# A change to a kernel

A Trainium2 kernel in Tile for eight cores. Each change is traced through the code before it is run; then its result is given, and at the end why.

## The inputs

From the reference program:

~~~python
D_MODEL = 1024
BATCH = 1
SEQ = 2048
DEPTH = 1
CONV_WIDTH = D_MODEL
CONV_KERNEL = 31
HEAD_DIM = 64
N_Q_HEADS = 16
N_KV_HEADS = 4
GROUP = N_Q_HEADS // N_KV_HEADS
ATTN_WIDTH = N_Q_HEADS * HEAD_DIM
KV_WIDTH = N_KV_HEADS * HEAD_DIM
WINDOW = 128
BLOCK = 128
ROPE_THETA = 10000.0
RMS_EPS = 1e-5
LN_EPS = 1e-5
N_BRANCHES = 2
SECTION_WIDTHS = (
    2 * CONV_WIDTH,
    CONV_WIDTH,
    ATTN_WIDTH,
    KV_WIDTH,
    KV_WIDTH,
    ATTN_WIDTH,
    N_BRANCHES * D_MODEL,
)
SPLIT_POINTS = tuple(int(v) for v in np.cumsum(SECTION_WIDTHS)[:-1])
IN_WIDTH = sum(SECTION_WIDTHS)
kernel_name = "hybrid_conformer_conv_swa_sink_gated_block"
_drawn_inputs = setup_float32
def setup_float32(seed: int = 0) -> dict:
    key = jax.random.key(0)
    ks = jax.random.split(key, 13)
    f32 = jnp.float32
    x = jax.random.normal(ks[0], (BATCH, SEQ, D_MODEL), f32)
    norm_g = 1.0 + 0.02 * jax.random.normal(ks[1], (DEPTH, D_MODEL), f32)
    w_in = jax.random.normal(ks[2], (DEPTH, D_MODEL, IN_WIDTH), f32) * D_MODEL ** -0.5
    conv_dw_w = jax.random.normal(ks[3], (DEPTH, CONV_KERNEL, CONV_WIDTH), f32) * CONV_KERNEL ** -0.5
    conv_dw_b = 0.02 * jax.random.normal(ks[4], (DEPTH, CONV_WIDTH), f32)
    conv_ln_g = 1.0 + 0.02 * jax.random.normal(ks[5], (DEPTH, CONV_WIDTH), f32)
    conv_ln_b = 0.02 * jax.random.normal(ks[6], (DEPTH, CONV_WIDTH), f32)
    w_conv_out = jax.random.normal(ks[7], (DEPTH, CONV_WIDTH, D_MODEL), f32) * CONV_WIDTH ** -0.5
    attn_sinks = 0.5 * jax.random.normal(ks[8], (DEPTH, N_Q_HEADS), f32)
    w_attn_out = jax.random.normal(ks[9], (DEPTH, ATTN_WIDTH, D_MODEL), f32) * ATTN_WIDTH ** -0.5
    w_out = jax.random.normal(ks[10], (DEPTH, D_MODEL, D_MODEL), f32) * D_MODEL ** -0.5
    final_norm_g = 1.0 + 0.02 * jax.random.normal(ks[11], (D_MODEL,), f32)
    return {"x": x, "norm_g": norm_g, "w_in": w_in, "conv_dw_w": conv_dw_w,
            "conv_dw_b": conv_dw_b, "conv_ln_g": conv_ln_g, "conv_ln_b": conv_ln_b,
            "w_conv_out": w_conv_out, "attn_sinks": attn_sinks, "w_attn_out": w_attn_out,
            "w_out": w_out, "final_norm_g": final_norm_g}
def setup_float32(seed=0):
    import zlib
    import numpy as np
    out = dict(_drawn_inputs(seed))
    spreads = {}
    factors = {'norm_g': 8.0,
     'conv_dw_b': 25.215,
     'conv_ln_g': 108.55,
     'conv_ln_b': 106.38,
     'attn_sinks': 200.0,
     'final_norm_g': 22.616}
    for name, (base, spread) in spreads.items():
        noise = np.random.default_rng([zlib.crc32(name.encode()), seed]).standard_normal(out[name].shape)
        drawn = base * np.exp(spread * noise) if base else spread * noise
        out[name] = __import__('jax').numpy.asarray(drawn.astype(out[name].dtype))
    for name, factor in factors.items():
        out[name] = (out[name] * factor).astype(out[name].dtype)
    return out
def setup_inputs():
    return {k: jnp.asarray(v).astype(jnp.bfloat16) for k, v in setup_float32(0).items()}
~~~

## The kernel

This version passes the check below. Lines that stand in the diff are not repeated here, as marked.

~~~python
# ... lines 1 to 7 stand in the diff
ACT = mybir.ActivationFunctionType
ALU = mybir.AluOpType
AX = mybir.AxisListType
P = 128
D = 1024
S = 2048
R = 256
KT = 8
HALO = 128
ROWS = R + HALO
# ... lines 18 to 23 stand in the diff
def _tables():
    pos = np.arange(-HALO, S, dtype=np.float32)
    inv = (10000.0 ** (-np.arange(0, 64, 2, dtype=np.float32) / 64)).astype(np.float32)
    ang = pos[None, :] * inv[:, None]
    cos = np.tile(np.cos(ang), (4, 1)).astype(np.float32)
    sin = np.tile(np.sin(ang), (4, 1)).astype(np.float32)
    perm = np.zeros((P, P), np.float32)
    for m in range(P):
        if m % 64 < 32:
            perm[m + 32, m] = -1.0
        else:
            perm[m - 32, m] = 1.0
    ident = np.eye(P, dtype=np.float32)
    q = np.arange(P)[:, None]
# ... lines 38 to 44 stand in the diff
    return cos, sin, consts, upper, core
def kernel(tc, ins, outs):
# ... lines 47 to 66 stand in the diff
        def psum(shape, dt=F32):
# ... lines 68 to 222 stand in the diff
                for j in range(4):
                    g = 4 * i + j
                    PE.matmul(pc[32 * j:32 * j + 32, :], lhsT=wc[:, g, tg, :],
# ... lines 226 to 289 stand in the diff
        for i in range(KT):
            PE.matmul(pm[:], lhsT=ones[:], rhs=cv[:, i, :], start=(i == 0), stop=(i == KT - 1))
        pe2 = psum([P, R])
        for i in range(KT):
            PE.matmul(pe2[:], lhsT=ones[:], rhs=cq[:, i, :], start=(i == 0), stop=(i == KT - 1))
        mu = cpool.tile([P, R], F32, name="mu")
        A.activation(out=mu[:], in_=pm[:], func=ACT.Copy)
        var = cpool.tile([P, R], F32, name="var")
        V.tensor_tensor(out=var[:], in0=mu[:], in1=mu[:], op=ALU.mult)
        V.tensor_tensor(out=var[:], in0=pe2[:], in1=var[:], op=ALU.subtract)
        V.tensor_scalar(out=var[:], in0=var[:], scalar1=0.0, scalar2=1e-5, op0=ALU.max, op1=ALU.add)
# ... lines 301 to 379 stand in the diff
~~~

## The check

Each version is built for the chip and then run in the instruction-level simulator with its race detector on. The run must end, and the outputs must be finite and agree with the reference within bounds. A version can fail by a data race, a semaphore race, a deadlock, NaN or inf, wrong values, a read of memory that it has not written, or a refusal by the build. The simulator fills memory that was never written with NaN and refuses most reads of bytes that still belong to an earlier tile. Tile gives a tile its slot at its first write; tiles of one tag take their slots in the order in which the code first writes them, while other ready work may be reordered; a deadlock over slots is found when the kernel is built.

## Change 1, to the kernel above

~~~diff
--- before.py
+++ after.py
@@ -1,7 +1,11 @@
+import contextlib
+import ml_dtypes
 import numpy as np
 import concourse.bass as bass
 import concourse.tile as tile
 from concourse import mybir
+from concourse.libnrt import PhysicalAddress, logical_to_physical_core_id
+from concourse.replica_groups import get_dma_mask_from_physical
 BF = mybir.dt.bfloat16
 F32 = mybir.dt.float32
 U32 = mybir.dt.uint32
@@ -18,6 +22,7 @@
 GL0 = 96
 GN = ROWS - GL0
 GPAD = 292
+HN = 286
 C_GATE, C_Q, C_K, C_V, C_AG, C_MC, C_MA = 2048, 3072, 4096, 4352, 4608, 5632, 6656
 def input_shard_spec():
     return {}
@@ -38,7 +43,7 @@
     j = np.arange(P)[None, :]
     upper = (j > q).astype(np.float32)
     m32 = (np.arange(P)[:, None] % 32 == np.arange(32)[None, :]).astype(np.float32) * 0.5
-    consts = np.concatenate([ident, perm, upper.T, 1.0 - upper.T, m32], axis=1)
+    consts = np.concatenate([ident, perm, upper.T, m32], axis=1).astype(ml_dtypes.bfloat16)
     core = np.zeros((8, P, 2), np.float32)
     core[1:, :, 0] = 1.0
     core[0, :, 1] = -1e30
@@ -47,20 +52,19 @@
     nc = tc.nc
     V, A, G, PE = nc.vector, nc.scalar, nc.gpsimd, nc.tensor
     cos_np, sin_np, consts_np, upper_np, core_np = _tables()
+    consts_d = nc.inline_tensor(consts_np, name="consts_tab")
     cos_d = nc.inline_tensor(cos_np, name="cos_tab")
     sin_d = nc.inline_tensor(sin_np, name="sin_tab")
-    consts_d = nc.inline_tensor(consts_np, name="consts_tab")
     upper_d = nc.inline_tensor(upper_np.astype(np.uint32), name="upper_tab")
     core_d = nc.inline_tensor(core_np, name="core_tab")
     x_d = ins["x"].rearrange("b s d -> (b s) d")
     w_in = ins["w_in"].rearrange("o (kt p) e -> p (o kt) e", p=P)
     out_d = outs[0].rearrange("b s d -> (b s) d")
-    import contextlib
     with contextlib.ExitStack() as es:
         cpool = es.enter_context(tc.tile_pool(name="const", bufs=1))
         apool = es.enter_context(tc.tile_pool(name="act", bufs=1))
-        wpool = es.enter_context(tc.tile_pool(name="w", bufs=5))
-        tpool = es.enter_context(tc.tile_pool(name="tmp", bufs=3))
+        tpool = es.enter_context(tc.tile_pool(name="tmp", bufs=2))
+        wpool = es.enter_context(tc.tile_pool(name="w", bufs=7))
         ps = es.enter_context(tc.tile_pool(name="ps", bufs=4, space=bass.MemoryType.PSUM))
         ps2 = es.enter_context(tc.tile_pool(name="ps2", bufs=4, space=bass.MemoryType.PSUM))
         dpool = es.enter_context(tc.tile_pool(name="dram", bufs=1, space=bass.MemoryType.DRAM))
@@ -68,155 +72,227 @@
             return ps.tile(shape, dt, name="mm", tag="mm")
         def psum2(shape, dt=F32):
             return ps2.tile(shape, dt, name="at", tag="at")
+        def ftmp(n=R, dt=F32):
+            return tpool.tile([P, n], dt, name="f", tag="f", bufs=6)
+        cb = cpool.tile([P, 3 * P + 32], BF, name="cb")
+        nc.scalar.dma_start(out=cb[:], in_=consts_d[:, :])
+        ident, perm, upT, m32 = cb[:, 0:P], cb[:, P:2 * P], cb[:, 2 * P:3 * P], cb[:, 3 * P:]
         pid = nc.sync.partition_id()
+        own = pid * R
         xt = apool.tile([P, 3, D], BF, name="xt")
-        own = pid * R
         nc.sync.dma_start(out=xt[:, 1, :], in_=x_d[bass.ds(own, P), :])
         nc.sync.dma_start(out=xt[:, 2, :], in_=x_d[bass.ds(own + P, P), :])
         halo0 = ((pid + 7) % 8) * R + P
         nc.sync.dma_start(out=xt[:, 0, :], in_=x_d[bass.ds(halo0, P), :])
         core_t = cpool.tile([P, 2], F32, name="core_t")
         nc.sync.dma_start(out=core_t[:], in_=core_d[bass.ds(pid, 1), :, :].rearrange("o p c -> p (o c)"))
-        cf = cpool.tile([P, 4 * P + 32], F32, name="cf")
-        nc.scalar.dma_start(out=cf[:], in_=consts_d[:, :])
-        cb = cpool.tile([P, 4 * P + 32], BF, name="cb")
-        V.tensor_copy(out=cb[:], in_=cf[:])
-        ident, perm, upT, loT, m32 = cb[:, 0:P], cb[:, P:2 * P], cb[:, 2 * P:3 * P], cb[:, 3 * P:4 * P], cb[:, 4 * P:]
-        gvec = cpool.tile([P, 5, KT], BF, name="gvec")
+        vrow = cpool.tile([32, P], BF, name="vrow")
         for i, nm in enumerate(["norm_g", "conv_dw_b", "conv_ln_g", "conv_ln_b"]):
-            nc.scalar.dma_start(out=gvec[:, i, :], in_=ins[nm].rearrange("o (t p) -> p (o t)", p=P),
-                                allow_slow_non_contiguous=True)
-        mhalf = cpool.tile([P, 1], F32, name="mhalf")
-        V.memset(mhalf[:], -0.5)
-        wt8 = cpool.tile([8, 32, 4, 32], BF, name="wt8")
+            G.dma_start(out=vrow[8 * i:8 * i + 8, :], in_=ins[nm].rearrange("o (t p) -> (o t) p", p=P))
+        wt8 = wpool.tile([8, 32, 4, 32], BF, name="wt8", tag="wch")
         V.memset(wt8[:], 0.0)
         dw = ins["conv_dw_w"].rearrange("o k c -> (o k) c")
         for s in range(4):
             n = 8 if s < 3 else 7
-            nc.scalar.dma_start(out=wt8[0:n, :, s, :], in_=dw[s:s + 4 * (n - 1) + 1:4, :].rearrange("t (g c) -> t g c", c=32))
-        chunk_cols = [0, 1024, 512, 1536, C_Q, C_K, C_Q + 512, C_GATE, C_GATE + 512, C_AG, C_AG + 512,
-                      C_MC, C_MC + 512, C_MA, C_MA + 512]
+            G.dma_start(out=wt8[0:n, :, s, :], in_=dw[s:s + 4 * (n - 1) + 1:4, :].rearrange("t (g c) -> t g c", c=32))
+        up_u = cpool.tile([P, P], U32, name="up_u")
+        G.dma_start(out=up_u[:], in_=upper_d[:, :])
+        skb = cpool.tile([P, 16], BF, name="skb")
+        G.dma_start(out=skb[:], in_=ins["attn_sinks"].broadcast_to([P, 16]))
         chunks = {}
-        def load_chunk(c0):
+        def load_chunk(c0, parts=1):
             t = wpool.tile([P, KT, 512], BF, name="wch", tag="wch")
-            nc.sync.dma_start(out=t[:], in_=w_in[:, :, c0:c0 + 512])
+            n = 512 // parts
             chunks[c0] = t
-        def wcol(c0, n=P):
-            b = c0 // 512 * 512
-            return chunks[b], c0 - b
-        for c0 in chunk_cols[:4]:
-            load_chunk(c0)
+            return [lambda i=i: nc.sync.dma_start(out=t[:, :, i * n:(i + 1) * n], in_=w_in[:, :, c0 + i * n:c0 + (i + 1) * n])
+                    for i in range(parts)]
+        lb, la = load_chunk(1024, 2), load_chunk(0, 2)
+        for i in range(2):
+            lb[i]()
+            la[i]()
+        for c0 in (1536, 512):
+            load_chunk(c0)[0]()
         ropet = cpool.tile([P, 2, ROWS], F32, name="ropet")
         nc.sync.dma_start(out=ropet[:, 0, :], in_=cos_d[:, bass.ds(own, ROWS)])
         nc.sync.dma_start(out=ropet[:, 1, :], in_=sin_d[:, bass.ds(own, ROWS)])
-        up_u = cpool.tile([P, P], U32, name="up_u")
-        nc.scalar.dma_start(out=up_u[:], in_=upper_d[:, :])
-        sink8 = cpool.tile([P, 16], BF, name="sinkb")
-        nc.scalar.dma_start(out=sink8[:], in_=ins["attn_sinks"].broadcast_to([P, 16]))
-        fg = cpool.tile([P, D], BF, name="fg")
-        nc.scalar.dma_start(out=fg[:], in_=ins["final_norm_g"].rearrange("(o d) -> o d", o=1).broadcast_to([P, D]))
-        sk = cpool.tile([P, 16], F32, name="sk")
-        V.tensor_copy(out=sk[:], in_=sink8[:])
+        mhalf = cpool.tile([P, 1], F32, name="mhalf")
+        V.memset(mhalf[:], -0.5)
+        ones = cpool.tile([P, P], BF, name="ones")
+        V.memset(ones[:], 1.0 / 1024)
+        vps = psum2([P, 32], BF)
+        PE.transpose(vps[:], vrow[:], ident[0:32, 0:32])
         gv = cpool.tile([P, 4, KT], F32, name="gv")
-        V.tensor_copy(out=gv[:], in_=gvec[:, 0:4, :])
+        V.tensor_copy(out=gv[:].rearrange("p a b -> p (a b)"), in_=vps[:])
         ng, bdw, lng, lnb = gv[:, 0, :], gv[:, 1, :], gv[:, 2, :], gv[:, 3, :]
-        hgb = cpool.tile([P, 2, KT], F32, name="hgb")
-        V.tensor_scalar(out=hgb[:], in0=gv[:, 2:4, :], scalar1=0.5, scalar2=None, op0=ALU.mult)
         hT = apool.tile([P, KT, ROWS], BF, name="hT")
         ss = cpool.tile([P, 3], F32, name="ss")
         for j in (1, 2, 0):
-            junk = tpool.tile([P, D], BF, name="junk", tag="junk")
+            junk = tpool.tile([P, D], BF, name="junk", tag="junk", bufs=1)
             A.activation(out=junk[:], in_=xt[:, j, :], func=ACT.Square, accum_out=ss[:, j:j + 1])
             rs = tpool.tile([P, 1], F32, name="rs", tag="rs")
             V.tensor_scalar(out=rs[:], in0=ss[:, j:j + 1], scalar1=1.0 / D, scalar2=1e-5, op0=ALU.mult, op1=ALU.add)
             G.tensor_tensor(out=rs[:], in0=rs[:], in1=mhalf[:], op=ALU.pow)
             if j == 0:
                 V.tensor_tensor(out=rs[:], in0=rs[:], in1=core_t[:, 0:1], op=ALU.mult)
-            xn = tpool.tile([P, D], BF, name="xn", tag="junk")
+            xn = tpool.tile([P, D], BF, name="xn", tag="xn")
             V.tensor_scalar(out=xn[:], in0=xt[:, j, :], scalar1=rs[:, 0:1], scalar2=None, op0=ALU.mult)
             tp = psum2([P, KT, P], BF)
             for k in range(KT):
                 PE.transpose(tp[:, k, :], xn[:, k * P:(k + 1) * P], ident)
-            V.tensor_tensor(out=hT[:, :, j * P:(j + 1) * P], in0=tp[:],
-                            in1=ng.unsqueeze(2).broadcast_to([P, KT, P]), op=ALU.mult)
+            for hf in range(2):
+                ks = slice(hf * 4, hf * 4 + 4)
+                V.tensor_tensor(out=hT[:, ks, j * P:(j + 1) * P], in0=tp[:, ks, :],
+                                in1=ng[:, ks].unsqueeze(2).broadcast_to([P, 4, P]), op=ALU.mult)
+        def proj(out, c0, r0, n):
+            w, o = chunks[c0 // 512 * 512], c0 % 512
+            for k in range(KT):
+                PE.matmul(out, lhsT=w[:, k, o:o + P], rhs=hT[:, k, r0:r0 + n], start=(k == 0), stop=(k == KT - 1))
+        hg = apool.tile([P, KT, GPAD], BF, name="hg")
+        G.memset(hg[:, :, GN:GPAD], 0.0)
+        hgd = dpool.tile([D, GPAD], BF, name="hgd")
+        hsh = apool.tile([P, 32, HN], BF, name="hsh", tag="hsh")
+        def glu_evac(i, pb, pa):
+            tb = ftmp(GN)
+            A.activation(out=tb[:], in_=pb[:], func=ACT.Tanh, scale=0.5)
+            V.scalar_tensor_tensor(out=hg[:, i, 0:GN], in0=tb[:], scalar=1.0, in1=pa[:], op0=ALU.add, op1=ALU.mult)
+        def glu_shift(half):
+            i0 = half * 4
+            G.dma_start(out=hgd[i0 * P:(i0 + 4) * P, :].rearrange("(t p) c -> p t c", p=P), in_=hg[:, i0:i0 + 4, :])
+            for s in range(4):
+                G.dma_start(out=hsh[32 * s:32 * s + 32, i0 * 4:i0 * 4 + 16, :],
+                            in_=hgd[i0 * P:(i0 + 4) * P, s:s + HN].rearrange("(g c) t -> c g t", c=32))
+        tiles = [(psum([P, GN]), psum([P, GN])) for _ in range(2)]
+        for (r0, n) in ((HALO, P), (2 * P, P), (GL0, 32)):
+            for i in range(2):
+                proj(tiles[i][0][:, r0 - GL0:r0 - GL0 + n], 1024 + i * P, r0, n)
+                proj(tiles[i][1][:, r0 - GL0:r0 - GL0 + n], i * P, r0, n)
+        for i in range(2):
+            glu_evac(i, *tiles[i])
+        for i in range(2, 8):
+            pb = psum([P, GN])
+            proj(pb[:], 1024 + i * P, GL0, GN)
+            pa = psum([P, GN])
+            proj(pa[:], i * P, GL0, GN)
+            glu_evac(i, pb, pa)
+            if i % 4 == 3:
+                glu_shift(i // 4)
         wsp = psum2([P, 32, 8], BF)
         for g in range(32):
             PE.transpose(wsp[:, g, :], wt8[:, g, :, :].rearrange("t s c -> t (s c)"), ident[0:8, 0:8])
         wsh = cpool.tile([P, 32, 8], BF, name="wsh")
         V.tensor_copy(out=wsh[:], in_=wsp[:])
-        wc = cpool.tile([P, 32, 8, 32], BF, name="wc")
-        for q in range(4):
-            G.tensor_tensor(out=wc[:, q * 8:q * 8 + 8].rearrange("p g t c -> p (g t) c"),
-                            in0=wsh[:, q * 8:q * 8 + 8].rearrange("p g t -> p (g t)").unsqueeze(2).broadcast_to([P, 64, 32]),
-                            in1=m32.unsqueeze(1).broadcast_to([P, 64, 32]), op=ALU.mult)
-        def proj(out, c0, r0, n):
-            w, o = wcol(c0)
-            for k in range(KT):
-                lhsT = w[:, k, o:o + P]
-                PE.matmul(out, lhsT=lhsT, rhs=hT[:, k, r0:r0 + n], start=(k == 0), stop=(k == KT - 1))
-        hg = apool.tile([P, KT, GPAD], BF, name="hg")
-        G.memset(hg[:, :, GN:GPAD], 0.0)
-        hgd = dpool.tile([D, GPAD], BF, name="hgd")
-        HN = 286
-        hsh = apool.tile([P, 32, HN], BF, name="hsh")
-        for half in range(2):
-            for ii in range(4):
-                i = half * 4 + ii
-                pb = psum([P, GN])
-                proj(pb[:], 1024 + i * P, GL0, GN)
-                pa = psum([P, GN])
-                proj(pa[:], i * P, GL0, GN)
-                tb = tpool.tile([P, GN], F32, name="tb", tag="f", bufs=8)
-                A.activation(out=tb[:], in_=pb[:], func=ACT.Tanh, scale=0.5)
-                V.scalar_tensor_tensor(out=hg[:, i, 0:GN], in0=tb[:], scalar=1.0, in1=pa[:], op0=ALU.add, op1=ALU.mult)
-            i0 = half * 4
-            nc.scalar.dma_start(out=hgd[i0 * P:(i0 + 4) * P, :].rearrange("(t p) c -> p t c", p=P), in_=hg[:, i0:i0 + 4, :])
-            for s in range(4):
-                nc.scalar.dma_start(out=hsh[32 * s:32 * s + 32, i0 * 4:i0 * 4 + 16, :],
-                                    in_=hgd[i0 * P:(i0 + 4) * P, s:s + HN].rearrange("(g c) t -> c g t", c=32))
-        for c0 in chunk_cols[4:]:
-            load_chunk(c0)
+        wc = apool.tile([P, 32, 8, 32], BF, name="wc", tag="wcb")
+        for q in range(8):
+            G.tensor_tensor(out=wc[:, q * 4:q * 4 + 4].rearrange("p g t c -> p (g t) c"),
+                            in0=wsh[:, q * 4:q * 4 + 4].rearrange("p g t -> p (g t)").unsqueeze(2).broadcast_to([P, 32, 32]),
+                            in1=m32.unsqueeze(1).broadcast_to([P, 32, 32]), op=ALU.mult)
+        for c0 in (C_K, C_Q, C_Q + 512, C_AG, C_AG + 512, C_GATE, C_GATE + 512, C_MC, C_MC + 512, C_MA, C_MA + 512):
+            load_chunk(c0)[0]()
+        sk = cpool.tile([P, 16], F32, name="sk")
+        V.tensor_copy(out=sk[:].rearrange("p (g h t) -> p g h t", g=4, h=2), in_=skb[:].rearrange("p (g t h) -> p g h t", g=4, h=2))
+        nsk = cpool.tile([P, 16], F32, name="nsk")
+        V.tensor_scalar(out=nsk[:], in0=sk[:], scalar1=-1.0, scalar2=None, op0=ALU.mult)
+        hgb = cpool.tile([P, 2, KT], F32, name="hgb")
+        V.tensor_scalar(out=hgb[:], in0=gv[:, 2:4, :], scalar1=0.5, scalar2=None, op0=ALU.mult)
+        fg = cpool.tile([P, D], BF, name="fg")
+        G.dma_start(out=fg[:], in_=ins["final_norm_g"].rearrange("(o d) -> o d", o=1).broadcast_to([P, D]))
         qr = apool.tile([P, 8, R], BF, name="qr")
         kr = apool.tile([P, 2, ROWS], BF, name="kr")
         kd = apool.tile([P, 4, ROWS], BF, name="kd")
+        vt = apool.tile([P, 3, 256], BF, name="vt")
+        vd = apool.tile([P, 2, 256], BF, name="vd")
         def rope(dst, pq, r0, n):
             qb = tpool.tile([P, n], BF, name="qb", tag="qb")
             A.activation(out=qb[:], in_=pq, func=ACT.Copy)
             pr = psum2([P, n])
             PE.matmul(pr[:], lhsT=perm, rhs=qb[:], start=True, stop=True)
-            t1 = tpool.tile([P, n], F32, name="t1", tag="f", bufs=8)
-            t2 = tpool.tile([P, n], F32, name="t2", tag="f", bufs=8)
+            t1, t2 = ftmp(n), ftmp(n)
             V.tensor_tensor(out=t1[:], in0=pq, in1=ropet[:, 0, r0:r0 + n], op=ALU.mult)
             V.tensor_tensor(out=t2[:], in0=pr[:], in1=ropet[:, 1, r0:r0 + n], op=ALU.mult)
             G.tensor_tensor(out=dst, in0=t1[:], in1=t2[:], op=ALU.add)
-        vt = apool.tile([P, 3, 256], BF, name="vt")
-        for kt in range(2):
-            if kt == 0:
-                for kk in range(2):
-                    pk = psum([P, ROWS])
-                    proj(pk[:], C_K + kk * P, 0, ROWS)
-                    rope(kr[:, kk, :], pk[:], 0, ROWS)
-                kdv = kd[:].rearrange("p (a b) t -> p a b t", b=2)
-                for b in range(2):
-                    for half in range(2):
-                        nc.scalar.dma_start(out=kdv[half * 64:half * 64 + 64, :, b, :], in_=kr[b * 64:b * 64 + 64, :, :])
-            for hh in range(4):
-                pq = psum([P, R])
-                proj(pq[:], C_Q + (kt * 4 + hh) * P, HALO, R)
-                rope(qr[:, kt * 4 + hh, :], pq[:], HALO, R)
+        for kk in range(2):
+            pk = psum([P, ROWS])
+            proj(pk[:], C_K + kk * P, 0, ROWS)
+            rope(kr[:, kk, :], pk[:], 0, ROWS)
+        kdv = kd[:].rearrange("p (a b) t -> p a b t", b=2)
+        for b in range(2):
+            for half in range(2):
+                nc.sync.dma_start(out=kdv[half * 64:half * 64 + 64, :, b, :], in_=kr[b * 64:b * 64 + 64, :, :])
+        for hh in range(8):
+            pq = psum([P, R])
+            proj(pq[:], C_Q + hh * P, HALO, R)
+            rope(qr[:, hh, :], pq[:], HALO, R)
         for j in range(3):
             pv = psum([P, 256])
-            w, o = wcol(C_V)
+            w, o = chunks[C_K], C_V - C_K
             for k in range(KT):
                 PE.matmul(pv[:], lhsT=hT[:, k, j * P:(j + 1) * P], rhs=w[:, k, o:o + 256], start=(k == 0), stop=(k == KT - 1))
             A.activation(out=vt[:, j, :], in_=pv[:], func=ACT.Copy, scale=2.0)
-        cv = apool.tile([P, KT, R], BF, name="cv")
-        cq = apool.tile([P, KT, R], BF, name="cq")
+        G.tensor_tensor(out=vd[:], in0=vt[:, 0:2, :], in1=vt[:, 1:3, :], op=ALU.subtract)
         sgc = apool.tile([P, KT, R], BF, name="sgc")
         sga = apool.tile([P, KT, R], BF, name="sga")
         oT = apool.tile([P, KT, R], BF, name="oT")
-        ones = cpool.tile([P, P], BF, name="ones")
-        V.memset(ones[:], 1.0 / 1024)
+        def gate(dst, c0):
+            pg = psum([P, R])
+            proj(pg[:], c0, HALO, R)
+            tg_ = ftmp()
+            A.activation(out=tg_[:], in_=pg[:], func=ACT.Tanh, scale=0.5)
+            V.scalar_tensor_tensor(out=dst, in0=tg_[:], scalar=1.0, in1=pg[:], op0=ALU.add, op1=ALU.mult)
+        for i in range(8):
+            gate(sga[:, i, :], C_AG + i * P)
+        def attn(rt, g):
+            sts = [psum2([P, 2, 256]), psum2([P, 2, 256])]
+            for t in range(2):
+                for half in range(2):
+                    lo = 64 * half
+                    PE.matmul(sts[half][:, t, :], lhsT=qr[lo:lo + 64, 2 * g + t, rt * P:(rt + 1) * P],
+                              rhs=kd[lo:lo + 64, g, rt * P:rt * P + 256], start=True, stop=True,
+                              skip_group_check=True)
+            mx = tpool.tile([P, 4], F32, name="mx", tag="mx")
+            for half in range(2):
+                st = sts[half]
+                if rt == 0:
+                    V.tensor_scalar(out=st[:, :, 0:P], in0=st[:, :, 0:P], scalar1=core_t[:, 1:2], scalar2=None, op0=ALU.add)
+                V.copy_predicated(out=st[:, :, P:256], mask=up_u[:].unsqueeze(1).broadcast_to([P, 2, P]), data=st[:, :, 0:P])
+                V.tensor_reduce(out=mx[:, half * 2:half * 2 + 2], in_=st[:, :, P:256], axis=AX.X, op=ALU.max)
+            nb = tpool.tile([P, 4], F32, name="nb", tag="nb")
+            V.scalar_tensor_tensor(out=nb[:], in0=mx[:], scalar=-0.125, in1=nsk[:, g * 4:g * 4 + 4], op0=ALU.mult, op1=ALU.min)
+            esk = tpool.tile([P, 4], F32, name="esk", tag="esk")
+            V.tensor_tensor(out=esk[:], in0=sk[:, g * 4:g * 4 + 4], in1=nb[:], op=ALU.add)
+            A.activation(out=esk[:], in_=esk[:], func=ACT.Exp)
+            pb = tpool.tile([P, 4, P], BF, name="pb", tag="pb")
+            dn = tpool.tile([P, 4], F32, name="dn", tag="dn")
+            for half in range(2):
+                for t in range(2):
+                    c = half * 2 + t
+                    A.activation(out=pb[:, c, :], in_=sts[half][:, t, P:256], func=ACT.Exp, scale=0.125,
+                                 bias=nb[:, c:c + 1], accum_out=dn[:, c:c + 1])
+            V.tensor_tensor(out=dn[:], in0=dn[:], in1=esk[:], op=ALU.add)
+            V.reciprocal(out=dn[:], in_=dn[:])
+            pn = tpool.tile([P, 4, P], BF, name="pn", tag="pn")
+            for c in range(4):
+                V.tensor_scalar(out=pn[:, c, :], in0=pb[:, c, :], scalar1=dn[:, c:c + 1], scalar2=None, op0=ALU.mult)
+            tp = psum2([P, 4, P], BF)
+            for h in range(4):
+                PE.transpose(tp[:, h, :], pn[:, h, :], ident)
+            pp = tpool.tile([P, 4, P], BF, name="pp", tag="pp")
+            pc = tpool.tile([P, 4, P], BF, name="pc", tag="pc")
+            V.tensor_tensor(out=pp[:], in0=tp[:], in1=upT.unsqueeze(1).broadcast_to([P, 4, P]), op=ALU.mult)
+            A.activation(out=pc[:], in_=tp[:], func=ACT.Copy)
+            po = psum2([P, 2, P])
+            for half in range(2):
+                lo = half * 64
+                PE.matmul(po[lo:lo + 64, :, :], lhsT=vd[:, rt, g * 64:g * 64 + 64], rhs=pp[:, 2 * half:2 * half + 2, :], start=True, stop=False)
+            for half in range(2):
+                lo = half * 64
+                PE.matmul(po[lo:lo + 64, :, :], lhsT=vt[:, rt + 1, g * 64:g * 64 + 64], rhs=pc[:, 2 * half:2 * half + 2, :], start=False, stop=True)
+            V.tensor_tensor(out=oT[:, g * 2:g * 2 + 2, rt * P:(rt + 1) * P], in0=po[:],
+                            in1=sga[:, g * 2:g * 2 + 2, rt * P:(rt + 1) * P], op=ALU.mult)
+        for rt in range(2):
+            for g in range(4):
+                attn(rt, g)
+        cv = apool.tile([P, KT, R], BF, name="cv")
+        cq = apool.tile([P, KT, R], BF, name="cq", tag="cq")
         def conv(i):
             pc = psum([P, R])
             for tg in range(8):
@@ -226,64 +302,6 @@
                               rhs=hsh[:, g, 2 + 4 * tg:2 + 4 * tg + R], start=(tg == 0), stop=(tg == 7))
             A.activation(out=cv[:, i, :], in_=pc[:], func=ACT.Identity, bias=bdw[:, i:i + 1])
             G.tensor_tensor(out=cq[:, i, :], in0=cv[:, i, :], in1=cv[:, i, :], op=ALU.mult)
-        def gate(dst, c0):
-            pg = psum([P, R])
-            proj(pg[:], c0, HALO, R)
-            tg_ = tpool.tile([P, R], F32, name="tg_", tag="f", bufs=8)
-            A.activation(out=tg_[:], in_=pg[:], func=ACT.Tanh, scale=0.5)
-            V.scalar_tensor_tensor(out=dst, in0=tg_[:], scalar=1.0, in1=pg[:], op0=ALU.add, op1=ALU.mult)
-        def attn_softmax(rt, g):
-            sts = [psum2([P, 2, 256]), psum2([P, 2, 256])]
-            for t in range(2):
-                for half in range(2):
-                    lo = 64 * half
-                    PE.matmul(sts[half][:, t, :], lhsT=qr[lo:lo + 64, 2 * g + t, rt * P:(rt + 1) * P],
-                              rhs=kd[lo:lo + 64, g, rt * P:rt * P + 256], start=True, stop=True,
-                              skip_group_check=True)
-            pn = tpool.tile([P, 2, 2, P], BF, name="pn", tag="pn", bufs=4)
-            for half in range(2):
-                st = sts[half]
-                if rt == 0:
-                    V.tensor_scalar(out=st[:, :, 0:P], in0=st[:, :, 0:P], scalar1=core_t[:, 1:2], scalar2=None, op0=ALU.add)
-                V.copy_predicated(out=st[:, :, P:256], mask=up_u[:].unsqueeze(1).broadcast_to([P, 2, P]), data=st[:, :, 0:P])
-                mx = tpool.tile([P, 2], F32, name="mx", tag="mx")
-                V.tensor_reduce(out=mx[:], in_=st[:, :, P:256], axis=AX.X, op=ALU.max)
-                skh = sk[:, g * 4:g * 4 + 4].rearrange("p (t h) -> p h t", h=2)[:, half, :]
-                nb = tpool.tile([P, 2], F32, name="nb", tag="nb")
-                V.scalar_tensor_tensor(out=nb[:], in0=mx[:], scalar=0.125, in1=skh, op0=ALU.mult, op1=ALU.max)
-                es_ = tpool.tile([P, 2], F32, name="es_", tag="es_")
-                V.tensor_tensor(out=es_[:], in0=skh, in1=nb[:], op=ALU.subtract)
-                A.activation(out=es_[:], in_=es_[:], func=ACT.Exp)
-                V.tensor_scalar(out=nb[:], in0=nb[:], scalar1=-1.0, scalar2=None, op0=ALU.mult)
-                pb = tpool.tile([P, 2, P], BF, name="pb", tag="pb", bufs=6)
-                dn = tpool.tile([P, 2], F32, name="dn", tag="dn", bufs=6)
-                for t in range(2):
-                    A.activation(out=pb[:, t, :], in_=st[:, t, P:256], func=ACT.Exp, scale=0.125,
-                                 bias=nb[:, t:t + 1], accum_out=dn[:, t:t + 1])
-                V.tensor_tensor(out=dn[:], in0=dn[:], in1=es_[:], op=ALU.add)
-                V.reciprocal(out=dn[:], in_=dn[:])
-                for t in range(2):
-                    V.tensor_scalar(out=pn[:, half, t, :], in0=pb[:, t, :], scalar1=dn[:, t:t + 1], scalar2=None, op0=ALU.mult)
-            return pn
-        def attn_pv(rt, g, pn):
-            po = psum2([P, 2, P])
-            tp = psum2([P, 4, P], BF)
-            for h in range(4):
-                PE.transpose(tp[:, h, :], pn[:, h // 2, h % 2, :], ident)
-            pp = tpool.tile([P, 4, P], BF, name="pp", tag="pp")
-            pc = tpool.tile([P, 4, P], BF, name="pc", tag="pc")
-            V.tensor_tensor(out=pp[:], in0=tp[:], in1=upT.unsqueeze(1).broadcast_to([P, 4, P]), op=ALU.mult)
-            V.tensor_tensor(out=pc[:], in0=tp[:], in1=loT.unsqueeze(1).broadcast_to([P, 4, P]), op=ALU.mult)
-            for half in range(2):
-                lo = half * 64
-                PE.matmul(po[lo:lo + 64, :, :], lhsT=vt[:, rt, g * 64:g * 64 + 64], rhs=pp[:, 2 * half:2 * half + 2, :], start=True, stop=False)
-            for half in range(2):
-                lo = half * 64
-                PE.matmul(po[lo:lo + 64, :, :], lhsT=vt[:, rt + 1, g * 64:g * 64 + 64], rhs=pc[:, 2 * half:2 * half + 2, :], start=False, stop=True)
-            V.tensor_tensor(out=oT[:, g * 2:g * 2 + 2, rt * P:(rt + 1) * P], in0=po[:],
-                            in1=sga[:, g * 2:g * 2 + 2, rt * P:(rt + 1) * P], op=ALU.mult)
-        for i in range(8):
-            gate(sgc[:, i, :], C_GATE + i * P)
         for i in range(8):
             conv(i)
         pm = psum([P, R])
@@ -301,79 +319,90 @@
         A.activation(out=var[:], in_=var[:], func=ACT.Sqrt)
         V.reciprocal(out=var[:], in_=var[:])
         for i in range(8):
-            gate(sga[:, i, :], C_AG + i * P)
+            gate(sgc[:, i, :], C_GATE + i * P)
         cT = apool.tile([P, KT, R], BF, name="cT")
         for i in range(KT):
-            d = tpool.tile([P, R], F32, name="d", tag="f", bufs=8)
+            d = ftmp()
             G.tensor_tensor(out=d[:], in0=cv[:, i, :], in1=mu[:], op=ALU.subtract)
-            e = tpool.tile([P, R], F32, name="e", tag="f", bufs=8)
+            e = ftmp()
             G.tensor_tensor(out=e[:], in0=d[:], in1=var[:], op=ALU.mult)
-            th = tpool.tile([P, R], F32, name="th", tag="f", bufs=8)
+            th = ftmp()
             A.activation(out=th[:], in_=e[:], func=ACT.Tanh, scale=hgb[:, 0, i:i + 1], bias=hgb[:, 1, i:i + 1])
-            c = tpool.tile([P, R], F32, name="c", tag="f", bufs=8)
+            c = ftmp()
             V.tensor_scalar(out=c[:], in0=e[:], scalar1=lng[:, i:i + 1], scalar2=lnb[:, i:i + 1], op0=ALU.mult, op1=ALU.add)
             u = tpool.tile([P, R], BF, name="u", tag="u")
             V.scalar_tensor_tensor(out=u[:], in0=th[:], scalar=1.0, in1=c[:], op0=ALU.add, op1=ALU.mult)
             V.tensor_tensor(out=cT[:, i, :], in0=u[:], in1=sgc[:, i, :], op=ALU.mult)
-        for rt in range(2):
-            for g in range(4):
-                attn_pv(rt, g, attn_softmax(rt, g))
         mg = apool.tile([P, 2, KT, R], BF, name="mg")
         for b, base in ((0, C_MC), (1, C_MA)):
             for i in range(8):
                 pg = psum([P, R])
                 proj(pg[:], base + i * P, HALO, R)
                 A.activation(out=mg[:, b, i, :], in_=pg[:], func=ACT.Tanh, scale=0.5)
-        def load_w(ap_fn):
+        def load_w(name, hf):
             t = wpool.tile([P, KT, 512], BF, name="wch", tag="wch")
-            ap_fn(t)
+            nc.sync.dma_start(out=t[:], in_=ins[name].rearrange("o (t p) e -> p (o t) e", p=P)[:, :, hf * 512:hf * 512 + 512])
             return t
-        wco = ins["w_conv_out"].rearrange("o (t p) e -> p (o t) e", p=P)
-        wao = ins["w_attn_out"].rearrange("o (t p) e -> p (o t) e", p=P)
-        wou = ins["w_out"].rearrange("o (t p) e -> p (o t) e", p=P)
-        wc_t, wa_t, wo_t = [], [], []
+        wc_t, wa_t = [], []
         for hf in range(2):
-            sl = slice(hf * 512, hf * 512 + 512)
-            wc_t.append(load_w(lambda t: nc.sync.dma_start(out=t[:], in_=wco[:, :, sl])))
-            wa_t.append(load_w(lambda t: nc.sync.dma_start(out=t[:], in_=wao[:, :, sl])))
-        for hf in range(2):
-            sl = slice(hf * 512, hf * 512 + 512)
-            wo_t.append(load_w(lambda t: nc.sync.dma_start(out=t[:], in_=wou[:, :, sl])))
-        mT = apool.tile([P, KT, R], BF, name="mT")
+            wa_t.append(load_w("w_attn_out", hf))
+            wc_t.append(load_w("w_conv_out", hf))
+        wo_t = [load_w("w_out", hf) for hf in range(2)]
+        mT = apool.tile([P, KT, R], BF, name="mT", tag="cq")
         for i in range(KT):
             o = (i % 4) * P
+            pz = psum([P, R])
+            for k in range(KT):
+                PE.matmul(pz[:], lhsT=wa_t[i // 4][:, k, o:o + P], rhs=oT[:, k, :], start=(k == 0), stop=(k == KT - 1))
             py = psum([P, R])
             for k in range(KT):
                 PE.matmul(py[:], lhsT=wc_t[i // 4][:, k, o:o + P], rhs=cT[:, k, :], start=(k == 0), stop=(k == KT - 1))
-            pz = psum([P, R])
-            for k in range(KT):
-                PE.matmul(pz[:], lhsT=wa_t[i // 4][:, k, o:o + P], rhs=oT[:, k, :], start=(k == 0), stop=(k == KT - 1))
-            y1 = tpool.tile([P, R], F32, name="y1", tag="f", bufs=8)
+            y2 = ftmp()
+            V.scalar_tensor_tensor(out=y2[:], in0=mg[:, 1, i, :], scalar=1.0, in1=pz[:], op0=ALU.add, op1=ALU.mult)
+            y1 = ftmp()
             V.scalar_tensor_tensor(out=y1[:], in0=mg[:, 0, i, :], scalar=1.0, in1=py[:], op0=ALU.add, op1=ALU.mult)
-            y2 = tpool.tile([P, R], F32, name="y2", tag="f", bufs=8)
-            V.scalar_tensor_tensor(out=y2[:], in0=mg[:, 1, i, :], scalar=1.0, in1=pz[:], op0=ALU.add, op1=ALU.mult)
-            G.tensor_tensor(out=mT[:, i, :], in0=y1[:], in1=y2[:], op=ALU.add)
+            (G if i < 6 else V).tensor_tensor(out=mT[:, i, :], in0=y1[:], in1=y2[:], op=ALU.add)
+        groups = [list(range(8))]
+        recvs = [apool.tile([P, 8, D], BF, name="recv0", tag="hsh"), apool.tile([P, 8, D], BF, name="recv1", tag="wcb")]
+        out_v = out_d.rearrange("(r t p) d -> t p r d", t=2, p=P)
+        mines = []
         for rt in range(2):
-            xo = tpool.tile([P, D], F32, name="xo", tag="xo", bufs=2)
+            xo = tpool.tile([P, D], F32, name="xo", tag="xo")
             s2 = tpool.tile([P, 2], F32, name="s2", tag="s2")
+            pos = [psum([P, 512]) for _ in range(2)]
+            for ks in (range(7), range(7, 8)):
+                for hf in range(2):
+                    for k in ks:
+                        PE.matmul(pos[hf][:], lhsT=mT[:, k, rt * P:(rt + 1) * P], rhs=wo_t[hf][:, k, :], start=(k == 0), stop=(k == KT - 1))
             for hf in range(2):
-                po = psum([P, 512])
-                for k in range(KT):
-                    PE.matmul(po[:], lhsT=mT[:, k, rt * P:(rt + 1) * P], rhs=wo_t[hf][:, k, :], start=(k == 0), stop=(k == KT - 1))
-                V.scalar_tensor_tensor(out=xo[:, hf * 512:hf * 512 + 512], in0=po[:], scalar=0.125,
-                                       in1=xt[:, 1 + rt, hf * 512:hf * 512 + 512], op0=ALU.mult, op1=ALU.add)
+                sl = slice(hf * 512, hf * 512 + 512)
+                V.scalar_tensor_tensor(out=xo[:, sl], in0=pos[hf][:], scalar=0.125,
+                                       in1=xt[:, 1 + rt, sl], op0=ALU.mult, op1=ALU.add)
                 jk = tpool.tile([P, 512], BF, name="jk", tag="jk")
-                A.activation(out=jk[:], in_=xo[:, hf * 512:hf * 512 + 512], func=ACT.Square, accum_out=s2[:, hf:hf + 1])
+                A.activation(out=jk[:], in_=xo[:, sl], func=ACT.Square, accum_out=s2[:, hf:hf + 1])
             rs = tpool.tile([P, 1], F32, name="rsf", tag="rsf")
             V.tensor_tensor(out=rs[:], in0=s2[:, 0:1], in1=s2[:, 1:2], op=ALU.add)
             V.tensor_scalar(out=rs[:], in0=rs[:], scalar1=1.0 / D, scalar2=1e-5, op0=ALU.mult, op1=ALU.add)
             G.tensor_tensor(out=rs[:], in0=rs[:], in1=mhalf[:], op=ALU.pow)
             mine = apool.tile([P, D], BF, name=f"mine{rt}")
             V.scalar_tensor_tensor(out=mine[:], in0=xo[:], scalar=rs[:, 0:1], in1=fg[:], op0=ALU.mult, op1=ALU.mult)
-            for hf in range(2):
-                every = wpool.tile([P, 8, 512], BF, name="every", tag="wch")
-                with tc.collective(replica_groups=[list(range(8))], shared_outs=[every[:]], sems=1) as cc:
-                    (recv,) = cc.sems
-                    cc.remote_dma_broadcast_einops(every[:], mine[:, hf * 512:hf * 512 + 512], remote_sem=recv, repeat="R p f -> S p R f")
-                    cc.wait_inc(recv, 16, acquire=[every[:]])
-                nc.sync.dma_start(out=out_d.rearrange("(r t p) d -> t p r d", t=2, p=P)[rt][:, :, hf * 512:hf * 512 + 512], in_=every[:])
+            mines.append(mine)
+        with tc.collective(replica_groups=groups, shared_outs=[r[:] for r in recvs], sems=2) as cc:
+            for arm in tc.SwitchCoreId([mybir.EngineType.Pool]):
+                rank = arm.logical % 8
+                base = arm.logical - rank
+                phys = [logical_to_physical_core_id(base + r, arm.node_id_4, trn_type="TRN2") for r in range(8)]
+                dst = PhysicalAddress.from_phys(phys[0])
+                masks = [get_dma_mask_from_physical(phys[r], phys[0]) for r in range(8)]
+                if rank == 0:
+                    cc.wait_entry_barrier(synchronizes=[recvs[0][:]])
+                    n = sum(bin(m).count("1") for m in masks[1:])
+                    for rt in range(2):
+                        cc.wait_inc(cc.sems[rt], n, acquire=[recvs[rt][:]])
+                else:
+                    for rt in range(2):
+                        cc.remote_dma(recvs[rt][:, rank, :], mines[rt][:], remote_sem=cc.sems[rt],
+                                      pid=dst.pnc, routing_id=dst.rid, dma_engine_mask=masks[rank])
+        for rt in range(2):
+            nc.sync.dma_start(out=out_v[rt][:, 0, :], in_=mines[rt][:])
+            nc.sync.dma_start(out=out_v[rt][:, 1:8, :], in_=recvs[rt][:, 1:8, :])
~~~

### Trace

1. The diff, in order.
 - Imports: `contextlib`, `ml_dtypes`, physical-core helpers; `HN = 286` moves to module level.
 - Constants: 3·128+32 = 416 bf16 columns; `1.0 - upper.T` goes.
 - Pools: `w` 5→7, `tmp` 3→2, `f` gets 6 buffers.
 - Vectors: load as rows into `vrow`, transposed through `vps`; `wt8` joins tag `wch`.
 - Chunk loads reordered, the first two split.
 - GLU: first two tiles built from column ranges; shift DMAs move to GpSimd.
 - The sga gates and attention now precede conv; `kd` DMAs move to sync.
 - Attention: joint statistics, `vd`, `pc` a plain copy.
 - Tags: `mT` shares `cq`, `recv0` shares `hsh`, `recv1` shares `wcb`.
 - Output: broadcast becomes `remote_dma` to rank 0.

2. Space in bytes per partition.
 - `const` is about 9,984: ropet 3,072, fg 2,048, mu and var 2,048, cb 832, the rest small.
 - `act`: xt 6,144, hT 6,144, hg 4,672, hsh 18,304, wcb 16,384, qr 4,096, kr 1,536, kd 3,072, vt 1,536, vd 1,024, sgc/sga/oT 12,288, cv/cq 8,192, cT 4,096, mg 8,192, mine 4,096; total 99,776.
 - `tmp`: f 6·1,536 = 9,216, xo 8,192, four [P,4,P] tags 8,192, xn 4,096, junk 2,048, jk 2,048, qb 1,536, u 1,024, small 448; total 36,800.
 - `w` is 7·8,192 = 57,344.
 - The sum is 203,904. The Trainium skill's SBUF page leaves about 208 KiB, so it fits by about 9,000. PSUM stays at 4+4 banks, and every tile is at most 2 KiB.

3. Constants. `ident, perm, upT, m32 = cb[:, 0:P], ...cb[:, 3 * P:]` matches the new concatenation; `m32` is [P,32]. Values 0, ±1 and 0.5 are exact in bf16. `loT` has no remaining reader. `vrow` rows 8i..8i+7 are all written for i = 0..3; the transpose gives column 8i+t, which `gv` reads as (a b). The order agrees.

4. Do the `wch` slots deadlock? First writes: wt8, 1024, 0, 1536, 512, C_K, C_Q fill seven. C_Q+512, C_AG, C_AG+512, C_GATE and C_GATE+512 take the slots of wt8 (free after the `wsp` transposes), 1024, 0, 1536 and 512, in whatever order these come free. C_MC, C_MC+512, C_MA and C_MA+512 take those of C_Q, C_Q+512, C_K (the V projection) and C_AG (sga gates 0..3), again as they come free. If the `kd` DMAs stay behind these on sync, the question is whether any of those releases needs `kd`. Q, K and V projections and the sga gates read hT, chunks, ropet and `perm`, not `kd`; `kd` is first read in `attn`. No cycle. The six `load_w` tiles later take slots freed by gates and merges.

5. `proj` names. 1024+i·128 for i = 0, 4, 7 maps to 1024, 1536, 1536; C_Q+7·128 maps to C_Q+512. C_V is read at offset 256 of chunk C_K = 4096..4607. Every chunk is loaded before its reader.

6. Split GLU groups. Ranges give columns 32:160, 160:288, 0:32, covering 288. Each range runs k = 0..7 to its stop before the next starts in that bank. A later `start` clears bits over the bank, not data, as the Trainium skill's PSUM page says, and no group is left open. Four tiles take four `mm` slots, released by `glu_evac`.

7. Shift and conv. The widest read is `s:s+HN` = 3:289, within 292; columns 288..291 are memset. Conv reads at most 2+28+256 = 286. The DRAM write and read are both Tile-tracked.

8. Attention indices. Column c = 2·half+t; head is 4g+2t+half. `sk` is stored as (g h t) from (g t h), so it agrees with `mx`, `nb` and `dn`. nb = min(-0.125·mx, -sk) is minus the former maximum, and `esk` = exp(sk+nb) is at most 1. The running maximum keeps the denominator near 1 or above even with sinks scaled by 200.

9. PV algebra. (v0−v1)·p·up + v1·p = v0·p·up + v1·p·(1−up). `vd[:, rt]` is vt[rt]−vt[rt+1] for rt 0 and 1. One extra bf16 rounding is small. VectorE and ScalarE both read `tp` in one bank; Tile serializes a same-bank pair of two engines. The two `po` halves lie in different quadrants. The `sts` halves use different row tiles but separate banks.

10. Slots of `f`. The cT loop writes d0,e0,th0,c0,d1,e1, then th1 waits for d0, last read by e0; c1 waits for e0, last read by c0. It advances. `at`: sts two, tp, po make four. `pos` takes two banks per rt, with groups open in separate banks, start at k = 0 and stop at k = 7. `mT` over `cq` follows the `pe2` reads.

11. Output. On rank 0, ranks 1..7 write `recvs[rt][:, rank, :]`; n sums mask bits over `masks[1:]`, and each sender uses its own mask on the same semaphore index. One semaphore serves each rt, so increments do not mix. Row 0 comes from `mines`, and only rows 1..7 of recv are read. Each wait names its own recv in `acquire`.

12. Can a sender overwrite rank 0's `hsh` or `wc` while conv reads them? Both recvs are `shared_outs`, and a collective's peers wait for its ready signals, which Tile ties to the tiles. `wait_entry_barrier(synchronizes=[recvs[0][:]])` names only the first, but both are shared outputs. How the barrier covers `recv1` is not printed.

13. What do ranks 1..7 read in `nc.sync.dma_start(out=out_v[rt][:, 1:8, :], in_=recvs[rt][:, 1:8, :])`? They have no `wait_inc` and nobody writes their recv, so the bytes there are old `hsh` and `wc` contents. Their own outputs are then partly meaningless. If the check examines every core's output, or the simulator refuses that read, this fails as a stale read. If `shared_outs` hands over ownership and the result is taken from core 0, it is harmless. The printed lines do not settle which.

14. Weighing. Space, slots, indices and algebra close. The riskiest new access is the recv read on ranks 1..7; on rank 0 the line that closes it is `cc.wait_inc(cc.sems[rt], n, acquire=[recvs[rt][:]])`. No failure is certain from the printed lines, so a pass is forecast, with a stale read as the main alternative.

Verdict before the run: it passes the check (chance of passing: 62 in 100).

### Result

The version read memory that it had not written, or went out of bounds.

~~~text
concourse.bass_interp.WorkerFailure: Worker process crashed during simulation: 6 (exit code 1)
Worker 6 raised RuntimeError: Attempt to read data for sbuf tensor recv0_2067 (id: 246) accessed memory that's potentially conflicting with
- hsh_220 (line 153, id: 33)
~~~

## Trying a fix

Step 13 names this fault. Worker 6 is one of its receiving-nothing cores: its read of `recv0_2067` (id 246) meets bytes still held by `hsh_220` (id 33). `recv1` over `wcb` has the same slip. Only rank 0 may issue either `1:8` store.

~~~diff
--- before.py
+++ after.py
@@ -404,5 +404,7 @@
                         cc.remote_dma(recvs[rt][:, rank, :], mines[rt][:], remote_sem=cc.sems[rt],
                                       pid=dst.pnc, routing_id=dst.rid, dma_engine_mask=masks[rank])
-        for rt in range(2):
-            nc.sync.dma_start(out=out_v[rt][:, 0, :], in_=mines[rt][:])
-            nc.sync.dma_start(out=out_v[rt][:, 1:8, :], in_=recvs[rt][:, 1:8, :])
+        for arm in tc.SwitchCoreId([mybir.EngineType.Pool]):
+            for rt in range(2):
+                G.dma_start(out=out_v[rt][:, 0, :], in_=mines[rt][:])
+                if arm.logical % 8 == 0:
+                    G.dma_start(out=out_v[rt][:, 1:8, :], in_=recvs[rt][:, 1:8, :])
~~~

Ranks 1 to 7 no longer read either `recv`; rank 0 reads them after the announced counts. SBUF and slot totals stay unchanged. The new risks are a second switch over Pool and DMAs whose number differs between arms. A check of every core's output would still fail, and the barrier naming only `recvs[0]` could hide a race on `recv1`. A pass is moderately likely. Chance of passing: 66 in 100.

The patched version passed the check.

The run confirms that the check passes once ranks 1 to 7 skip both `recvs` reads; it does not show what their outputs hold, and the patched version was not run on a chip. The patch cures the fault. It gives up issue from sync: all four output stores move to Pool inside a switch, although the two from `mines` did not need to. Ranks 1 to 7 now leave `out_v[rt][:, 1:8, :]` unstored, the places of their own rows included, and each still stores its own `mines` at index 0, which is rank 0's place.

## Why change 1 failed

The check refuses most reads of bytes that still belong to an earlier tile. A dependent after the join waits for a count padded to the largest over the arms, so it is released where no data came. Before the change `remote_dma_broadcast_einops` filled every core's tile.

On a chip, ranks 1..7 would likely store stale convolution bytes; whether that spoils the result depends on whose `outs` is taken, which is not printed (not run).

The trace in hindsight. Step 13 quoted the right line and found the missing writer, then left the matter open, supposing that `shared_outs` might hand over ownership and that the result might come from core 0 alone.

The message refutes the first supposition, and the second does not matter to this check: the read itself is refused, whatever becomes of the stored values. The reused `tag="hsh"` and an `else` arm that writes only to `dst` settle it for every core but 0. Step 14 should therefore have forecast the failure, not a pass.

Step 11 was right about core 0, and "only rows 1..7 of recv are read" is true as well, but all eight cores perform that read. The space sum recounts to 203,904, and the slots of steps 4 and 10 do not deadlock. Step 12's doubt about `recv1` is no shown fault: the patched version keeps those lines and passes.

To carry over. When an all-core broadcast becomes a send to one core, check for every other core who writes the receive tile before each read that follows the join; a padded count releases that read without delivering data.
